# A change to a kernel

A Trainium2 kernel in raw Bass. Each change is traced through the code before it is run; then its result is given, and at the end why.

## The inputs

From the reference program:

~~~python
D_MODEL = 1024
BATCH = 1
SEQ = 256
DEPTH = 2
DEC_BATCH = 8
DEC_SEQ = 1
PAST_LEN = 1024
PAGE_SIZE = 128
HEAD_DIM = 128
ROPE_THETA = 500000.0
EPS = 1e-6
QBLK = 128
NEG = -1e30
N_EVEN = (DEPTH + 1) // 2
N_ODD = DEPTH // 2
A_HEADS = 4
A_QK_DIM = HEAD_DIM // 2
A_WIDTH = A_HEADS * HEAD_DIM
B_HEADS = 4
B_WIDTH = B_HEADS * HEAD_DIM
IDX_HEADS = 4
IDX_DIM = 64
IDX_TOPK = 256
C_HEADS = 4
C_WIDTH = C_HEADS * HEAD_DIM
CMP_BLK = 32
CMP_STRIDE = 16
CMP_HIDDEN = 256
SEL_BLK = 64
N_SEL = 16
C_WINDOW = 512
FORCE_BONUS = 1e4
D_PAIRS = ((128, 1), (512, 4), (2048, 16))
D_HEADS = 4
D_WIDTH = D_HEADS * HEAD_DIM
EVEN_SPLITS = (A_WIDTH, A_WIDTH, A_WIDTH, A_WIDTH, B_WIDTH, HEAD_DIM, HEAD_DIM, B_WIDTH, IDX_HEADS * IDX_DIM, IDX_DIM, IDX_HEADS)
E_EVEN = sum(EVEN_SPLITS)
ODD_SPLITS = (C_WIDTH, HEAD_DIM, HEAD_DIM, HEAD_DIM, HEAD_DIM, HEAD_DIM, HEAD_DIM, 3 * C_HEADS, C_WIDTH) + (D_WIDTH,) * (3 * len(D_PAIRS)) + (D_WIDTH,)
E_ODD = sum(ODD_SPLITS)
~~~

The reference program's inputs, by name, type and shape:

~~~text
x_prompt: float32 [1, 256, 1024]
x_sample: float32 [8, 1, 1024]
cache_a_k: float32 [1, 80, 128, 4, 2, 64]
cache_a_v: float32 [1, 80, 128, 4, 128]
cache_b_k: float32 [1, 80, 128, 128]
cache_b_v: float32 [1, 80, 128, 128]
cache_b_idx: float32 [1, 80, 128, 64]
cache_c_cmp_k: float32 [1, 80, 128, 128]
cache_c_cmp_v: float32 [1, 80, 128, 128]
cache_c_sel_k: float32 [1, 80, 128, 128]
cache_c_sel_v: float32 [1, 80, 128, 128]
state_c_win_k: float32 [1, 8, 512, 128]
state_c_win_v: float32 [1, 8, 512, 128]
state_d_k0: float32 [1, 8, 128, 4, 128]
state_d_v0: float32 [1, 8, 128, 4, 128]
state_d_k1: float32 [1, 8, 512, 4, 128]
state_d_v1: float32 [1, 8, 512, 4, 128]
state_d_k2: float32 [1, 8, 1024, 4, 128]
state_d_v2: float32 [1, 8, 1024, 4, 128]
page_table: int32 [8, 8]
pre_norm: float32 [2, 1024]
post_norm: float32 [2, 1024]
w_in_even: float32 [1, 1024, 3652]
w_out_even: float32 [1, 1024, 1024]
diff_lambda: float32 [1, 4, 64]
w_in_odd: float32 [1, 1024, 6924]
w_out_odd: float32 [1, 1024, 1024]
cmp_pos: float32 [1, 2, 32, 128]
cmp_w1: float32 [1, 2, 32, 128, 256]
cmp_w2: float32 [1, 2, 256, 128]
~~~

## The kernel

This version passes the check below. Parts that the changes do not touch are left out, as marked.

~~~python
import math
from contextlib import ExitStack
import numpy as np
import concourse.bass as bass
from concourse import mybir
F32 = mybir.dt.float32
I32 = mybir.dt.int32
ALU = mybir.AluOpType
ACT = mybir.ActivationFunctionType
AX = mybir.AxisListType
D = 1024
KT = D // 128
HD = 128
H = 4
# ... lines 15 to 20 left out
EPS = 1e-6
NEG = -1e30
BIG = 3e38
TOK = ((0, 128), (128, 128), (256, 8))
# ... lines 25 to 30 left out
PAIRS = ((128, 1), (512, 4), (2048, 16))
# ... lines 32 to 34 left out
NC_S, NC_P = 63, 15
# ... lines 36 to 45 left out
    at = 0
# ... lines 47 to 57 left out
        at, n = CONST[name]
# ... lines 59 to 113 left out
    at = 1804
# ... lines 115 to 136 left out
    return sum(n for _, n in CHUNKS[l][i])
# ... lines 138 to 149 left out
    for _ in range(n):
# ... lines 151 to 153 left out
def even_order():
# ... lines 155 to 158 left out
        b, half = products.pop(0)
# ... lines 160 to 216 left out
    side = {0: [values.pop(0)], 2: [("a_norm", 0)], 4: [("a_norm", 1)], 7: [("second", 0, 0)], 8: [("second", 0, 1)], 10: [("kc_turn",)], 12: [("mixed", 0, 0), ("turn_mix", 0, 0)],
            13: [("spread", "a"), ("kept",)], 14: [("mixed", 0, 1), ("turn_mix", 0, 1), ("a_norm", 2), ("own_mask",)],
# ... lines 219 to 228 left out
        order += side.get(i, [])
    assert not keys
    order += [("gelu", 1, 0), ("out_rows", 0, 0, 0), ("turn", "b"), ("gelu", 1, 1), ("out_rows", 0, 0, 1),
              ("turn_new", "b")]
# ... lines 233 to 239 stand in the diff
def odd_order():
    dec = ([("query", "c"), ("cmp_scores",), ("cmp_turn",), ("cmp_values",), ("spread", "cmp"), ("key", "c")]
           + shared("c") + [("key", "w")] + shared("w") + [("d_scores",), ("d_turn",)]
           + [("d_values", g, s) for g in range(3) for s in range(2)] + [("d_new_values",), ("spread", "d")])
# ... lines 244 to 246 left out
    extra = {1: [("turn_x", 1, 2), ("decode_rows", 1, 0)],
# ... lines 248 to 256 left out
    for gap in range(30):
        i, t = gap // 2, gap % 2
        if i <= LAST[1]:
            if gap == 1:
                order += [("turn_x", 1, 1), ("xn", 1, 2)]
# ... lines 262 to 273 left out
        order += [("score_d", *products[gap], 1)] if gap in products else []
        order += extra.get(gap, [])
        units_at(order, gap, starts)
        if t and i in GATED[1]:
            order.append(("gate", 1, i))
# ... lines 279 to 286 stand in the diff
    def __init__(self, full, free, view, banks):
        self.full, self.free, self.view, self.banks = full, free, view, banks
        self.made = self.read = 0
    def claim(self, k=1):
        at = self.made % self.banks
        assert at + k <= self.banks
        self.made += k
        self.filling = self.view[:, at * 512:(at + k) * 512]
        return max(0, self.made - self.banks)
    def arrive(self, k=1):
        at = self.read % self.banks
        self.read += k
        self.reading = self.view[:, at * 512:(at + k) * 512]
# ... lines 300 to 302 left out
def build(nc, ins, outs):
    ctx = ExitStack()
    with ctx:
# ... lines 306 to 308 left out
        def sem(name):
            if name not in sems:
                sems[name] = ctx.enter_context(nc.semaphore(name))
            return sems[name]
# ... lines 313 to 319 left out
        Z = sb("Z", [128, 3 * E_ODD])
# ... lines 321 to 323 left out
        X = sb("X", [128, 3, D])
        NW = sb("NW", [128, D])
        PD = sb("PD", [128, 2048])
# ... lines 327 to 339 left out
        KTs = NW[:, :].rearrange("p (a b) -> p a b", a=4)
        SRC = SA[0:32, 128:192]
        kept_blocks = PD[0:8, 1024:2048]
# ... lines 343 to 345 left out
        HR = [SM[:, 0, 0:512], PD[:, 0:512]]
        HS = PD[0:8, 512:1024]
# ... lines 348 to 360 left out
        stat = sb("stat", [128, 80])
# ... lines 362 to 369 left out
        psum = ctx.enter_context(nc.psum_tensor("psum", [128, 8 * 512], F32))
        T = Ring(sem("T_full"), sem("T_free"), psum[:, 0:1024], 2)
        S = Ring(sem("S_full"), sem("S_free"), psum[:, 1024:2048], 2)
        P = Ring(sem("P_full"), sem("P_free"), psum[:, 2048:3072], 2)
# ... lines 374 to 380 left out
        Y = [Z[:, R0 + t * D:R0 + (t + 1) * D] for t in range(3)]
# ... lines 382 to 385 left out
        squared = Z[:, R0 + 5120:R0 + 6144]
# ... lines 387 to 409 left out
        def weights(name, parts, at=None):
# ... lines 411 to 417 left out
        def projection(l, i):
            parts, at = [], 0
            for c, n in CHUNKS[l][i]:
                src = w_in[l][0].rearrange("(k p) n -> p k n", p=128)[:, :, c:c + n]
# ... lines 422 to 424 left out
        def output_weights(l, slots):
            for c, at in zip((0, 1), slots):
                src = w_out[l][0].rearrange("(k p) n -> p k n", p=128)[:, :, c * 512:(c + 1) * 512]
# ... lines 428 to 430 left out
        for kv in (0, 1):
            for half in (1, 0):
                src = ins["cmp_w1"][0, kv, half * 16:half * 16 + 16].rearrange("r d h -> d r h")
# ... lines 434 to 438 left out
        def halves(cache, half, bs, n):
# ... lines 440 to 442 left out
        def d_part(kv, g, j):
            src = ins[f"state_d_{kv}{g}"][0].rearrange("b (n j) h e -> n j b (h e)", j=PAIRS[g][1])[:, 0]
# ... lines 445 to 513 left out
        level, seen, marks, latest = {}, {}, {}, [None, 0]
        def count(s, by=1):
            level[s.name] = level.get(s.name, 0) + by
            latest[:] = [s, level[s.name]]
            return level[s.name]
        def due(who, name, k=1):
            seen[who, name] = seen.get((who, name), 0) + k
            return seen[who, name]
        def mark(name, s, value):
            marks[name] = (s, value)
        def release(name, s, value):
            released[name] = (s, value)
# ... lines 526 to 528 left out
        copied = {}
# ... lines 530 to 587 left out
        OUTS = {0: [], 1: []}
# ... lines 589 to 620 left out
        def moved(name, n):
            src, dst = ins["state_" + name], outs["s_" + name]
# ... lines 623 to 633 left out
        def stream(eng, name, parts):
# ... lines 635 to 638 left out
            for part in parts:
                if part[0] == "w":
                    _, src, n, total, at = part
                    eng.dma_start(ap(slot[:, at:at + 1], [total, KT], [1, n]), src).then_inc(arrived, 16)
                elif part[0] == "full":
                    _, src = part
                    a, b = src.shape[1:]
                    eng.dma_start(ap(slot[:, 0:1], [b, a], [1, b]), src).then_inc(arrived, 16)
                elif part[0] == "rows":
                    _, src, n = part
# ... lines 649 to 668 left out
        def _(pe):
# ... lines 670 to 685 left out
            def to_xT(what, view_of, t):
                n = TOK[t][1]
                pe.wait_ge(sem(what), due("pe", what))
# ... lines 689 to 695 left out
            def turn_x(l, t):
                if (l, t) == (0, 0):
                    pe.wait_ge(sem("ident_in"), 16)
                to_xT("xn", lambda k: PD[:, k * 128:(k + 1) * 128], t)
                mark(("xn_read", l, t), T.full, T.made)
                if (l, t) == (0, 2):
                    release("turn_x0", T.full, T.made)
            def turn_mix(l, t):
# ... lines 704 to 721 left out
            def rows(l, i, t):
                pe.wait_ge(*arrival[f"win{l}_{i}"])
                prompt_rows(t, slot_of(f"win{l}_{i}"), chunk_width(l, i))
                copied[l, i, t] = (P.filling, P.made)
            def decode_rows(l, i):
                decode_rows_of(slot_of(f"win{l}_{i}"), chunk_width(l, i))
                release(f"win{l}_{i}", P.full, P.made)
                copied[l, i, 2] = (P.filling, P.made)
# ... lines 730 to 735 stand in the diff
            def cache(kv, b):
                name = f"rows{kv}_{b // 2}"
                pe.wait_ge(*arrival[name])
                slot = slot_of(name)
                for rq in range(2):
# ... lines 741 to 746 left out
                if b % 2:
                    release(name, T.full, T.made)
                turned["rows", kv] = T.made
            def compress(kv, r):
# ... lines 751 to 757 left out
                if r == 0:
                    pe.wait_ge(sem("tail_set"), due("pe", "tail_set"))
# ... lines 760 to 765 left out
                if r == CB - 1:
                    last.then_inc(sem("w1_used"), 1)
                    release(name, sem("w1_used"), kv + 1)
                    mark(("upper_done", kv), sem("w1_used"), kv + 1)
                if r == BLK_ORDER[-1]:
                    last.then_inc(P.full, 2)
                    release(name, P.full, P.made)
            def second(kv, j):
                if j == 0:
                    pe.wait_ge(sem("gelu"), due("pe", "gelu"))
# ... lines 776 to 783 left out
            def kc_turn():
                pe.wait_ge(sem("kc_roped"), due("pe", "kc_roped"))
# ... lines 786 to 1155 left out
            def d_turn():
                pe.wait_ge(sem("dec_probs"), due("pe", "dec_probs"))
# ... lines 1158 to 1163 left out
            def d_values(g, j):
                if g == 0 and j == 0:
                    pe.wait_ge(sem("dec_pd"), due("pe", "dec_pd"))
# ... lines 1167 to 1171 left out
                for b in range(4 * j, 4 * j + 4):
                    c = 32 * (b % 4)
                    last = mm(DB.filling[c:c + 32, :], PD[0:n, g * 256 + b * 32:g * 256 + b * 32 + 32],
# ... lines 1175 to 1177 left out
                release(name, sem("dv_used"), 2 * g + j + 1)
            def d_new_values():
                pe.wait_ge(P.free, copied[1, LAST[1], 2][1])
# ... lines 1181 to 1185 left out
            stages = dict(index=do_index, pos=pos, turn_x=turn_x, turn_mix=turn_mix, rows=rows, decode_rows=decode_rows,
                          out_rows=out_rows, out_decode_rows=out_decode_rows, cache=cache, compress=compress, second=second,
# ... lines 1188 to 1199 left out
        def _(eng):
            act = nc.scalar.activation
            copy = nc.scalar.copy
            asked = []
            def t_copy(dst, src):
                copy(dst, src).then_inc(T.free, 1)
                eng.wait_ge(T.free, count(T.free))
            def t_arrive():
                eng.wait_ge(T.full, T.arrive())
# ... lines 1209 to 1217 stand in the diff
            def xn(l, t):
                if l == 0:
                    if t == 0:
                        eng.wait_ge(sem("stat_zero"), 1)
                    eng.wait_ge(sem(f"x_in{t}"), 16)
                else:
                    eng.wait_ge(sem("x_next"), due("act", "x_next"))
                norm(t, X[:, t, :], squared if l else PD[:, 1024:2048])
            def to_xT(t):
                n = TOK[t][1]
# ... lines 1228 to 1234 left out
            def turn_x(l, t):
                to_xT(t)
            def turn_mix(l, t):
                to_xT(t)
            def set_end(kv):
                copy(ap(rowsT[:, 512:513], [PLANE, 16]), posT[:, kv * CB + 16:kv * CB + 32])\
                    .then_inc(sem("act_chain"), 1)
                eng.wait_ge(sem("act_chain"), count(sem("act_chain")))
# ... lines 1243 to 1246 left out
            def do_lam():
                eng.wait_ge(sem("lam_in"), 1)
                act(lam[:, 2:4], lam[:, 0:2], ACT.Exp).then_inc(sem("lam_exp"), 1)
                eng.wait_ge(sem("lam_exp"), count(sem("lam_exp")))
            def settle(l, i, t):
                eng.wait_ge(sem("gated"), due("act", "gated"))
                eng.sem_inc(P.free, 1)
                count(P.free)
            def copy_z(l, i, t):
# ... lines 1256 to 1260 left out
                n = TOK[t][1]
# ... lines 1262 to 1264 left out
                pp = P.reading
                if at:
                    signal = sem("act_chain") if w else P.free
                    copy(z[:, c:c + at], pp[0:n, 0:at]).then_inc(signal, 1)
                    eng.wait_ge(signal, count(signal))
                if w:
                    act(z[:, c + at:c + at + w], pp[0:n, at:at + w], ACT.Tanh, scale=0.5).then_inc(sem("gate_tanh"), 1)
                    eng.wait_ge(sem("gate_tanh"), count(sem("gate_tanh")))
                    if l:
                        settle(l, i, t)
                mark(("z", l, i, t), P.free, level[P.free.name])
                if (l, i) == (1, 2):
                    g = z[:, ZO["gl"]:ZO["gl"] + 12]
                    act(g, g, ACT.Tanh, scale=0.5).then_inc(sem("gl_tanh"), 1)
                    eng.wait_ge(sem("gl_tanh"), count(sem("gl_tanh")))
            def rows(l, i, t):
                copy_z(l, i, t)
            def quarters(z, n, signal):
                q = n // 4
                for g in range(4):
                    s = signal if g == 3 else sem("act_chain")
                    copy(z[0:8, g * q:(g + 1) * q], P.reading[32 * g:32 * g + 8, 0:q]).then_inc(s, 1)
                    eng.wait_ge(s, count(s))
            def decode_rows(l, i):
# ... lines 1289 to 1295 left out
                mark(("z", l, i, 2), P.free, level[P.free.name])
                if (l, i) == (1, 2):
                    g = z[0:8, ZO["gl"]:ZO["gl"] + 12]
                    act(g, g, ACT.Tanh, scale=0.5).then_inc(sem("gl_tanh"), 1)
                    eng.wait_ge(sem("gl_tanh"), count(sem("gl_tanh")))
            def gate(l, i):
# ... lines 1302 to 1304 left out
                quarters(z[:, c:c + n], n, sem("act_chain"))
                if level.get("gate_tanh_s"):
                    eng.wait_ge(sem("gate_used"), level["gate_tanh_s"])
                for g in range(at // 128, 4):
                    s = sem("gate_tanh_s") if g == 3 else sem("act_chain")
                    act(GS[:, g * 128 - at:g * 128 - at + 128], P.reading[32 * g:32 * g + 8, 0:128], ACT.Tanh, scale=0.5)\
                        .then_inc(s, 1)
# ... lines 1312 to 1334 stand in the diff
                    t_copy(ap(rowsT[:, rq * 4 * PLANE + b * 64:rq * 4 * PLANE + b * 64 + 1],
                              [PLANE, 4], [8 * PLANE, 2], [1, 64]),
                           ap(tp[:, 0:1], [128, 4], [1, 2], [2, 64]))
            def compress(kv, r):
                if r == CB - 1:
                    eng.wait_ge(*marks["upper_done", kv])
                    copy(ap(rowsT[:, 511:512], [PLANE, 16]), posT[:, kv * CB:kv * CB + 16]).then_inc(sem("tail_set"), 1)
                    eng.wait_ge(sem("tail_set"), count(sem("tail_set")))
            def hidden_copy(kv, hp, step, n, out, free, banks):
                for h in range(2):
                    signal, by = (free, banks) if h else (sem("act_chain"), 1)
                    act(out[h], hp[:, h * step:h * step + n], ACT.Identity, bias=bias1[:, kv, h:h + 1]).then_inc(signal, by)
                    eng.wait_ge(signal, count(signal, by))
                eng.sem_inc(sem("hid"), 1)
                count(sem("hid"))
            def hid_out(kv):
                eng.wait_ge(P.full, P.arrive(2))
                hp = P.reading
                copy(bias1[:, kv, :], ap(hp[:, 511:512], [512, 2])).then_inc(sem("act_chain"), 1)
                eng.wait_ge(sem("act_chain"), count(sem("act_chain")))
# ... lines 1355 to 1357 left out
            def gelu(kv, part):
                if part == 1:
                    eng.wait_ge(sem("gelu_in"), due("act", "gelu_in"))
                    act(hid2[kv], hid2[kv], ACT.Tanh, scale=GELU_C).then_inc(sem("gelu_tanh"), 1)
                    eng.wait_ge(sem("gelu_tanh"), count(sem("gelu_tanh")))
# ... lines 1363 to 1366 left out
            def do_prep(l, k):
                p = preps[l][k]
                tp = t_arrive()
                if p["after"] is not None:
                    eng.wait_ge(*marks["qk", p["after"]])
                if (l, k) == (0, 0):
                    eng.wait_ge(*marks["index_scores"])
                w = 128 * len(p["blocks"])
                t_copy(QK[0:p["rows"], p["slot"], 0:w], tp[0:p["rows"], 0:w])
            def scores(n):
                u = units[n]
                nk = u["nk"]
                eng.wait_ge(*marks["softened", n])
                for m in range(u["maps"]):
                    x = SM[:, n % 2, m * nk:(m + 1) * nk]
                    signal = sem("act_chain")
                    if m == u["maps"] - 1:
                        signal = sem("exp_a" if u["kind"] == "a" else "probs")
                    act(x, x, ACT.Exp, scale=-1.0, bias=stat[:, (n % 2) * 4 + m:(n % 2) * 4 + m + 1],
                        accum_out=stat[:, 64 + (n % 4) * 4 + m:65 + (n % 4) * 4 + m]).then_inc(signal, 1)
                    eng.wait_ge(signal, count(signal))
            def probs(n):
                u = units[n]
                blocks = u["pmaps"] * u["kt"]
                for i0 in range(0, blocks, 4):
                    k = min(4, blocks - i0)
                    tp = t_arrive()
                    if i0 == 0 and n:
                        eng.wait_ge(*marks["o", n - 1])
# ... lines 1396 to 1426 left out
            def dec_exp(rows, n, x):
                eng.wait_ge(sem("dec_scaled"), due("act", "dec_scaled"))
                act(x[0:rows, 0:n], x[0:rows, 0:n], ACT.Exp, scale=-1.0, bias=stat[0:rows, 20:21],
                    accum_out=stat[0:rows, 21:22]).then_inc(sem("dec_exp"), 1)
# ... lines 1431 to 1443 left out
                        signal = T.free if j else sem("act_chain")
# ... lines 1445 to 1450 left out
                    signal = T.free if j else sem("act_chain")
# ... lines 1452 to 1497 left out
            def cmp_turn():
# ... lines 1499 to 1501 left out
                    .then_inc(sem("act_chain"), 1)
                eng.wait_ge(sem("act_chain"), count(sem("act_chain")))
                t_copy(SA[0:NC_S, 96:128], tp[0:NC_S, 0:32])
                eng.sem_inc(sem("imp_T"), 1)
                count(sem("imp_T"))
                eng.sem_inc(sem("dec_pd"), 1)
                count(sem("dec_pd"))
            def d_scores():
                dec_exp(32, 387, SR[1])
            def d_turn():
                tp = t_arrive()
                eng.wait_ge(sem("pd_zero"), due("act", "pd_zero"))
                for g in range(3):
                    n = DN[g]
                    signal = T.free if g == 2 else sem("act_chain")
                    copy(ap(PD[0:n, g * 256:g * 256 + 1], [36, NB], [1, H]),
                         ap(tp[0:n, g * 32:g * 32 + 1], [4, NB], [1, H])).then_inc(signal, 1)
                    eng.wait_ge(signal, count(signal))
                dec_new(32, 3, "dec_pd")
            stages = dict(xn=xn, turn_x=turn_x, turn_mix=turn_mix, pos=pos, lam=do_lam, rows=rows,
                          decode_rows=decode_rows, out_rows=out_rows, out_decode_rows=out_decode_rows, norm_y=norm_y,
# ... lines 1523 to 1532 left out
        def _(eng):
            V = nc.vector
            tt, ts, stt = V.tensor_tensor, V.tensor_scalar, V.scalar_tensor_tensor
            mul, add, sub = ALU.mult, ALU.add, ALU.subtract
            step = sem("dve_chain")
            def wait_own(s, by=1):
                eng.wait_ge(s, count(s, by))
            def rope_of(x, heads, stride, half, table):
# ... lines 1541 to 1553 left out
                tt(hi, hi, ap(RT[0:n, 0:1], [w, heads], [1, half]), add).then_inc(step, 1)
                wait_own(step)
            def gelu_in(hx, x2):
                eng.wait_ge(sem("hid"), due("dve", "hid"))
                for x, y in zip(hx, x2):
                    tt(y, x, x, mul).then_inc(step, 1)
                    wait_own(step)
                    ts(y, y, 0.044715, 1.0, mul, add).then_inc(step, 1)
# ... lines 1562 to 1564 left out
                eng.sem_inc(sem("gelu_in"), 1)
                count(sem("gelu_in"))
            def gelu_out(hx, x2):
                eng.wait_ge(sem("gelu_tanh"), due("dve", "gelu_tanh"))
                for x, y in zip(hx, x2):
                    ts(y, y, 1.0, 0.5, add, mul).then_inc(step, 1)
                    wait_own(step)
                    tt(x, x, y, mul).then_inc(step, 1)
# ... lines 1573 to 1584 stand in the diff
                tt(x, r, r, mul).then_inc(step, 1)
                wait_own(step)
                tt(x, x, ms, mul).then_inc(step, 1)
                wait_own(step)
                ts(x, x, -0.5, 1.5, mul, add).then_inc(step, 1)
                wait_own(step)
                tt(r, r, x, mul).then_inc(step, 1)
                wait_own(step)
                return r
            def xn(l, t):
                r = norm(t)
                n = TOK[t][1]
                if t:
                    eng.wait_ge(*marks["xn_read", l, t - 1])
                eng.wait_ge(sem("pre_in"), 16 * (l + 1))
                stt(PD[0:n, 0:1024], X[0:n, t, :], r, NWP[0:n, :], mul, mul).then_inc(sem("xn"), 1)
# ... lines 1601 to 1613 stand in the diff
                eng.wait_ge(sem("const_in"), 16)
                V.tensor_copy(ap(RT[0:8, 128:129], [2, 64], [1, 2]), ap(C("e64", 8)[:, 0:1], [1, 64], [0, 2]))\
                    .then_inc(step, 1)
                wait_own(step)
                eng.wait_ge(sem("table_in"), 16)
# ... lines 1619 to 1622 left out
                ts(at, O.reading[:, 0:8], float(SUB), C("sub"), mul, add).then_inc(O.free, 1)
# ... lines 1624 to 1626 left out
                for half in range(2):
                    ts(index2[:, half, :], at, 2.0, float(half), mul, add).then_inc(sem("index"), 1)
                    wait_own(sem("index"))
            def do_lam():
                eng.wait_ge(sem("extra_in"), 48)
                for j in range(2):
                    V.tensor_tensor_reduce(out=RT[:, 128:192], in0=lamr[:, j * 128:j * 128 + 64],
                                           in1=lamr[:, j * 128 + 64:j * 128 + 128], scale=1.0, scalar=0.0,
                                           op0=mul, op1=add, accum_out=lam[:, j:j + 1]).then_inc(step, 1)
                    wait_own(step)
                eng.sem_inc(sem("lam_in"), 1)
# ... lines 1638 to 1640 left out
                ts(lam[:, 5:6], lam[:, 4:5], LAM_INIT, -1.0, add, mul).then_inc(step, 1)
                wait_own(step)
                ts(coef[:, 0:1], C("mone", 64), lam[0:64, 5:6], None, mul).then_inc(step, 1)
                wait_own(step)
                tt(coef[:, 1:2], coef[:, 0:1], C("mzero", 64), add).then_inc(step, 1)
                wait_own(step)
            def after_copy(l, i, t):
                n = TOK[t][1]
                z = zt[l][t][0:n]
                if i in GATED[l] and t < 2:
                    at, w = GATED[l][i]
                    eng.wait_ge(sem("gate_tanh"), due("dve", "gate_tanh"))
                    g = z[:, CHUNK_Z[l][i] + at:CHUNK_Z[l][i] + at + w]
                    ts(g, g, 1.0, 0.5, add, mul).then_inc(step, 1)
                    wait_own(step)
                    tt(g, g, copied[l, i, t][0][0:n, at:at + w], mul).then_inc(sem("gated"), 1)
                    wait_own(sem("gated"))
                for name, heads, stride, half in ROPED[l].get(i, ()):
                    eng.wait_ge(*marks["z", l, i, t])
# ... lines 1660 to 1662 left out
                    eng.sem_inc(sem("roped"), 1)
                    count(sem("roped"))
                if (l, i) == (1, 2):
                    eng.wait_ge(sem("gl_tanh"), due("dve", "gl_tanh"))
                    g = z[:, ZO["gl"]:ZO["gl"] + 12]
                    ts(g, g, 1.0, 0.5, add, mul).then_inc(step, 1)
                    wait_own(step)
            def gated(l, i):
                at, w = GATED[l][i]
                eng.wait_ge(sem("gate_tanh_s"), due("dve", "gate_tanh_s"))
                c = CHUNK_Z[l][i] + at
                g = zt[l][2][0:8, c:c + w]
                ts(GS[:, 0:w], GS[:, 0:w], 1.0, 0.5, add, mul).then_inc(step, 1)
# ... lines 1676 to 1678 left out
                if i == LAST[l]:
                    eng.sem_inc(sem("z_done"), 1)
# ... lines 1681 to 1684 left out
            def scores(n):
# ... lines 1686 to 1692 left out
                for m in range(u["maps"]):
# ... lines 1694 to 1697 left out
                    V.tensor_tensor_reduce(out=out, in0=scored, in1=u["mask"], scale=-u["scale"], scalar=BIG,
                                           op0=add, op1=ALU.min,
                                           accum_out=stat[:, (n % 2) * 4 + m:(n % 2) * 4 + m + 1]).then_inc(signal, by)
# ... lines 1701 to 1870 left out
            def head_rows(l, wide, bank, banks=1):
                eng.wait_ge(bank.full, bank.arrive(banks))
                src = ap(bank.reading[:, 0:1], [128 if wide else 0, H], [1, 128])
# ... lines 1874 to 1907 left out
            def score_a(b, half):
# ... lines 1909 to 1916 left out
                V.tensor_reduce(ap(SA[:, half * 256 + b * 8:half * 256 + b * 8 + 1], [64, 4], [1, 8]),
                                ap(slot[:, 0:1], [512, 4], [64, 8], [1, 64]), AX.X, add).then_inc(sem("scored"), 1)
                wait_own(sem("scored"))
            def new_a():
                zs = zt[0][2]
                for m in (0, 1):
# ... lines 1923 to 1926 left out
                    V.tensor_reduce(small[0:8, 32 + 4 * m:36 + 4 * m], ap(RT[0:8, 0:1], [64, 4], [1, 64]), AX.X, add)\
                        .then_inc(signal, 1)
                    wait_own(signal)
            def own_a():
                eng.wait_ge(DB.full, DB.arrive())
                V.tensor_tensor_reduce(out=small[0:64, 0:8], in0=DB.reading[0:64, 0:8], in1=C("hm64", 64), scale=1.0,
                                       scalar=0.0, op0=mul, op1=add, accum_out=small[0:64, 11:12]).then_inc(DB.free, 1)
                wait_own(DB.free)
            def a_scores(half):
                eng.wait_ge(DB.full, DB.arrive())
                ts(SRA[:, half * 512:(half + 1) * 512], DB.reading[0:64, :], -0.125, None, mul).then_inc(DB.free, 1)
# ... lines 1938 to 1941 left out
                tt(stat[0:64, 22:23], stat[0:64, 22:23], coef[:, 1:2], mul).then_inc(step, 1)
                wait_own(step)
                ts(SRA[:, 0:1025], SRA[:, 0:1025], stat[0:64, 22:23], None, mul).then_inc(step, 1)
                wait_own(step)
                dec_new(64, [1024], C("bm64", 64), SRA)
                V.memset(PD[:, :], 0.0).then_inc(step, 1)
                wait_own(step)
            def a_turn():
                eng.wait_ge(sem("pair_in"), 1)
                tt(ap(PD[:, 0:1], [256, ROWS], [36, NB], [1, H]), ap(SA[:, 0:1], [64, ROWS], [8, NB], [2, H]),
                   ap(SA[:, 1:2], [64, ROWS], [8, NB], [2, H]), add).then_inc(step, 1)
                wait_own(step)
                tt(PNT[:, 1, 0:32], ap(PNT[:, 0, 0:1], [2, 32]), ap(PNT[:, 0, 1:2], [2, 32]), add)\
# ... lines 1955 to 1959 left out
            def a_norm(t):
                n = TOK[t][1]
                o, r = zt[0][t][0:n, ZE["qa"]:ZE["qa"] + 512], stat[0:n, 24 + 4 * t:28 + 4 * t]
                for h in range(H):
                    oh = o[:, 128 * h:128 * h + 128]
                    V.tensor_tensor_reduce(out=RT[0:n, 0:128], in0=oh, in1=oh, scale=1.0, scalar=0.0, op0=mul, op1=add,
                                           accum_out=r[:, h:h + 1]).then_inc(step, 1)
                    wait_own(step)
                ts(r, r, 1.0 / HD, EPS, mul, add).then_inc(sem("a_squares"), 1)
                wait_own(sem("a_squares"))
                eng.wait_ge(sem("a_rms"), due("dve", "a_rms"))
                V.reciprocal(r, stat[0:n, 44:48]).then_inc(step, 1)
                wait_own(step)
                ts(r, r, 1.0 - LAM_INIT, None, mul).then_inc(step, 1)
# ... lines 1974 to 1979 left out
                wait_own(step)
            def mixed(l, t):
                eng.sem_inc(sem("mix"), 1)
                count(sem("mix"))
            def out_rows(l, c, t):
# ... lines 1985 to 1990 stand in the diff
                tt(g, g, zt[1][t][0:n, ZO["qc"]:ZO["qc"] + 512], mul).then_inc(sem("mix"), 1)
                wait_own(sem("mix"))
            def gelu(kv, part):
                (gelu_out if part else gelu_in)([hid[kv]], [hid2[kv]])
            def second(kv, j):
                eng.wait_ge(O.full, O.arrive())
                o = O.reading
                dst = VC[0:NC_S, 4 * j:4 * j + 4, :] if kv else kc_rows[0:NC_S, j * 512:(j + 1) * 512]
                src = ap(o[0:NC_S, 0:1], [HD, 4], [1, HD]) if kv else o[0:NC_S, :]
                V.tensor_copy(dst, src).then_inc(O.free, 1)
                wait_own(O.free)
                if (kv, j) == (0, 1):
                    rope_of(kc_rows[0:NC_S, 0:1], NB, HD, 16, C("ropec", NC_S))
                    eng.sem_inc(sem("kc_roped"), 1)
            def fold(kv, half):
                eng.wait_ge(O.full, O.arrive())
                o = O.reading
# ... lines 2008 to 2011 left out
                else:
                    tt(part, part, o[:, 0:CH], add).then_inc(O.free, 1)
                    wait_own(O.free)
                    eng.sem_inc(sem("hid_partials"), 1)
# ... lines 2016 to 2019 left out
            def second_prompt(kv):
                eng.wait_ge(O.full, O.arrive())
                dst = VCp[0:NC_P, :] if kv else BM[0:NC_P, 128:256]
                V.tensor_copy(dst, O.reading[0:NC_P, 0:128]).then_inc(O.free, 1)
                wait_own(O.free)
                if kv == 0:
                    rope_of(BM[0:NC_P, 128:129], 1, HD, 16, C("ropecp", NC_P))
                    eng.sem_inc(sem("kcp_roped"), 1)
            def score_d(g, j, half):
# ... lines 2029 to 2032 left out
                for b in range(2 * half, 2 * half + 2):
                    eng.wait_ge(S.full, S.arrive())
                    k = slot[0:n, b * 512:(b + 1) * 512]
                    tt(k, k, S.reading[0:n, :], mul).then_inc(S.free, 1)
# ... lines 2037 to 2039 left out
                V.tensor_reduce(SA[0:n, g * 32 + 16 * j:g * 32 + 16 * j + 16],
                                ap(slot[0:n, 0:1], [128, 16], [1, 128]), AX.X, add).then_inc(sem("scored"), 1)
                wait_own(sem("scored"))
            def cmp_scores():
                eng.wait_ge(DB.full, DB.arrive())
                ts(SRC[:, 0:NC_S], DB.reading[0:32, 0:NC_S], -(HD ** -0.5), None, mul).then_inc(DB.free, 1)
                wait_own(DB.free)
                dec_soft(32, NC_S, HD ** -0.5, 0, None, SRC)
                ts(SRC[:, 0:NC_S], SRC[:, 0:NC_S], stat[0:32, 22:23], None, mul).then_inc(sem("dec_probs"), 1)
                wait_own(sem("dec_probs"))
                zero_pd()
            def cmp_turn():
                eng.wait_ge(sem("imp_T"), 1)
                V.tensor_reduce(small[0:NC_S, 24:32], ap(SA[0:NC_S, 96:97], [4, NB], [1, H]), AX.X, add)\
# ... lines 2054 to 2067 left out
            def d_scores():
                for g in range(3):
# ... lines 2070 to 2072 left out
                    V.tensor_reduce(small[0:8, 32 + 4 * g:36 + 4 * g], ap(HR[1][0:8, 0:1], [128, H], [1, 128]),
                                    AX.X, add).then_inc(step, 1)
                    wait_own(step)
                eng.sem_inc(sem("own_d"), 1)
                eng.wait_ge(O.full, O.arrive())
                tt(ap(small[0:32, 0:1], [4, 3], [1, H]), ap(O.reading[0:32, 0:1], [4, 3], [1, H]),
                   ap(C("hm32", 32)[:, 0:1], [0, 3], [1, H]), mul).then_inc(O.free, 1)
                wait_own(O.free)
                V.tensor_reduce(small[0:32, 12:15], ap(small[0:32, 0:1], [4, 3], [1, H]), AX.X, add).then_inc(step, 1)
# ... lines 2082 to 2085 left out
                s = DB.reading
                for g in range(3):
                    signal = DB.free if g == 2 else step
                    ts(SR[1][0:32, g * 128:g * 128 + DN[g]], s[0:32, g * 128:g * 128 + DN[g]], -(HD ** -0.5),
# ... lines 2090 to 2092 left out
                ts(SR[1][0:32, 0:387], SR[1][0:32, 0:387], stat[0:32, 22:23], None, mul).then_inc(step, 1)
# ... lines 2094 to 2098 left out
            V.memset(stat[:, :], 0.0).then_inc(sem("stat_zero"), 1)
# ... lines 2100 to 2104 left out
            stages = dict(xn=xn, norm_y=norm_y, index=do_index, lam=do_lam, rows=rows, decode_rows=decode_rows,
# ... lines 2106 to 2110 left out
                          out_rows=out_rows, mix=mix, gelu=gelu, second=second, fold=fold, hidden=hidden,
# ... lines 2112 to 2117 left out
        def _(sp):
            sp.dma_start(X[:, 0, :], ins["x_prompt"][0, 0:128, :]).then_inc(sem("x_in0"), 16)
            sp.dma_start(C("ident"), ins["const"][:, 0:128]).then_inc(sem("ident_in"), 16)
            def load_norm(dst, name, l, s):
                w = ins[name][l]
                sp.dma_start(dst, bass.AP(w.tensor, w.offset, [[0, 128], [1, D]])).then_inc(sem(s), 16)
            load_norm(NWP, "pre_norm", 0, "pre_in")
            page = ins["page_table"]
            sp.dma_start(table[:, :], bass.AP(page.tensor, page.offset, [[1, NPG], [NPG, NB]]),
                         allow_slow_non_contiguous=True).then_inc(sem("table_in"), 16)
            sp.dma_start(X[:, 1, :], ins["x_prompt"][0, 128:256, :]).then_inc(sem("x_in1"), 16)
            sp.dma_start(X[0:8, 2, :], ins["x_sample"].rearrange("b o d -> b (o d)")).then_inc(sem("x_in2"), 16)
            sp.dma_start(const[:, 128:N_CONST], ins["const"][:, 128:N_CONST]).then_inc(sem("const_in"), 16)
            for name, queue, parts in items:
                if queue == "sp":
                    stream(sp, name, parts)
                if name == "win0_0":
                    sp.dma_start(W2[:, :, :, :].rearrange("p k h d -> p (k h) d"),
                                 ins["cmp_w2"][0].rearrange("k (h p) d -> p (k h) d", p=128)).then_inc(sem("extra_in"), 16)
                    sp.dma_start(posr, ins["cmp_pos"][0].rearrange("k r d -> (k r) d")).then_inc(sem("extra_in"), 16)
                    sp.dma_start(lamr, bass.AP(ins["diff_lambda"].tensor, ins["diff_lambda"].offset, [[0, 128], [1, 256]]))\
                        .then_inc(sem("extra_in"), 16)
                if name == "w1s0_0":
# ... lines 2141 to 2149 stand in the diff
                    sp.wait_ge(sem("roped"), n_roped)
                    for out, src in OUTS[1][0:EARLY1]:
                        sp.dma_start(out, src).then_inc(sem("out0"), 16)
                if name == "wout1_1":
                    sp.wait_ge(*marks["keys_used", "w", TILES["w"] - 1])
                    load_norm(NW[:, :], "post_norm", 1, "post_in")
# ... lines 2156 to 2168 stand in the diff
        def _(pool):
            pool.wait_ge(sem("index"), 3)
            moves = list(MOVES)
            for name, queue, parts in items:
                if queue == "pool":
                    stream(pool, name, parts)
                    for _ in range(MOVED_AFTER.get(name, MOVED_AFTER.get(name[:2], 0))):
                        if moves:
                            dst, src = moves.pop(0)
                            pool.dma_start(dst, src).then_inc(sem("moved"), 16)
            for dst, src in moves:
                pool.dma_start(dst, src).then_inc(sem("moved"), 16)
# ... lines 2181 to 2185 left out
def out_shapes():
    seq, dec = 256, NB
    o = [("y_prompt", (1, seq, D)), ("y_sample", (dec, 1, D))]
# ... lines 2189 to 2204 left out
def kernel(**inputs):
# ... lines 2206 to 2208 left out
    arrays, ins, outs = {}, {}, {}
    for name in NAMES + ("const",):
        a = constants() if name == "const" else np.ascontiguousarray(inputs[name])
        arrays[f"in_{name}"] = a
        ins[name] = nc.dram_tensor(f"in_{name}", a.shape, mybir.dt.from_np(a.dtype), kind="ExternalInput").ap()
    shapes = out_shapes()
    for name, shape in shapes:
        outs[name] = nc.dram_tensor(f"out_{name}", shape, F32, kind="ExternalOutput").ap()
    build(nc, ins, outs)
    r = run_bass_kernel_spmd(nc, [arrays], core_ids=[0])
    return tuple(r.results[0][f"out_{name}"] for name, _ in shapes)
~~~

## The check

Each version is built for the chip and then run in the instruction-level simulator with its race detector on. The run must end, and the outputs must be finite and agree with the reference within bounds. A version can fail by a data race, a semaphore race, a deadlock, NaN or inf, wrong values, a read of memory that it has not written, or a refusal by the build. The simulator fills memory that was never written with NaN and refuses most reads of bytes that still belong to an earlier tile.

## Change 1, to the kernel above

~~~diff
--- before.py
+++ after.py
@@ -233,7 +233,7 @@
     order += [("values", "b", s) for s in range(3)]
     order += [("out_rows", 0, 1, 0), ("values", "b", 3), ("second", 1, 0), ("spread", "b"), ("second", 1, 1),
               ("mixed", 0, 2), ("turn_mix", 0, 2), ("norm_y", 0, 0), ("out_decode_rows", 0, 0), ("xn", 1, 0),
-              ("out_rows", 0, 1, 1), ("out_decode_rows", 0, 1), ("turn_x", 1, 0), ("norm_y", 0, 1), ("xn", 1, 1),
+              ("out_rows", 0, 1, 1), ("norm_y", 0, 1), ("out_decode_rows", 0, 1), ("turn_x", 1, 0), ("xn", 1, 1),
               ("norm_y", 0, 2)]
     assert sum(e[1] for e in order if e[0] == "top") == TOPK_S // 8
     return order
@@ -279,8 +279,9 @@
         decode(order, dec, late)
     assert not dec
     order += [("mix", 0), ("turn_mix", 1, 0), ("mix", 1), ("turn_mix", 1, 1), ("mix", 2), ("out_rows", 1, 0, 0),
-              ("turn_mix", 1, 2), ("out_rows", 1, 1, 0), ("norm_y", 1, 0), ("out_rows", 1, 0, 1), ("out_rows", 1, 1, 1),
-              ("norm_y", 1, 1), ("out_decode_rows", 1, 0), ("out_decode_rows", 1, 1), ("norm_y", 1, 2)]
+              ("turn_mix", 1, 2), ("out_rows", 1, 1, 0), ("norm_y", 1, 0), ("out_rows", 1, 0, 1),
+              ("out_decode_rows", 1, 0), ("out_decode_rows", 1, 1), ("norm_y", 1, 2), ("out_rows", 1, 1, 1),
+              ("norm_y", 1, 1)]
     return order
 ORDER = even_order() + odd_order()
 class Ring:
@@ -730,6 +731,8 @@
             def out_rows(l, c, t):
                 pe.wait_ge(*arrival[f"wout{l}_{c}"])
                 prompt_rows(t, slot_of(f"wout{l}_{c}"), 512)
+                copied["y", l, c, t] = (P.filling, P.made)
+                release(f"wout{l}_{c}", P.full, P.made)
             def out_decode_rows(l, c):
                 decode_rows_of(slot_of(f"wout{l}_{c}"), 512)
                 release(f"wout{l}_{c}", P.full, P.made)
@@ -1209,9 +1212,10 @@
                 return T.reading
             def norm(t, src, scratch):
                 n = TOK[t][1]
-                act(scratch[0:n], src[0:n], ACT.Square, accum_out=stat[0:n, 60 + t:61 + t])\
-                    .then_inc(sem("squares"), 1)
-                eng.wait_ge(sem("squares"), count(sem("squares")))
+                if src is not None:
+                    act(scratch[0:n], src[0:n], ACT.Square, accum_out=stat[0:n, 60 + t:61 + t])\
+                        .then_inc(sem("squares"), 1)
+                    eng.wait_ge(sem("squares"), count(sem("squares")))
                 eng.wait_ge(sem("mean_square"), due("act", "mean_square"))
                 act(stat[0:n, 56 + t:57 + t], stat[0:n, 52 + t:53 + t], ACT.Sqrt).then_inc(sem("rms"), 1)
                 eng.wait_ge(sem("rms"), count(sem("rms")))
@@ -1312,23 +1316,32 @@
                     eng.wait_ge(s, count(s))
                 eng.sem_inc(P.free, 1)
                 count(P.free)
-            def y_copy(l, c, t):
-                n = TOK[t][1]
+            def y_squares(l, c, t):
+                scratch = (PD[:, 1024:2048] if l else squared)[:, c * 512:(c + 1) * 512]
+                at = 60 + t if c else 44 + t
+                signal = sem("squares") if c else sem("y_squared")
                 eng.wait_ge(P.full, P.arrive())
-                pp = P.reading
-                copy(Y[t][0:n, c * 512:(c + 1) * 512], pp[0:n, :]).then_inc(P.free, 1)
-                eng.wait_ge(P.free, count(P.free))
+                act(scratch, P.reading[:, :], ACT.Square, accum_out=stat[:, at:at + 1]).then_inc(signal, 1)
+                eng.wait_ge(signal, count(signal))
+                if c == 0:
+                    y_taken()
+            def y_taken():
+                eng.wait_ge(sem("y_weighted"), due("act", "y_weighted"))
+                eng.sem_inc(P.free, 1)
+                count(P.free)
             def out_rows(l, c, t):
                 if (c, t) == (0, 0):
                     eng.wait_ge(sem("y_free"), l + 1)
                     if l:
                         eng.wait_ge(sem("out0"), 16 * (len(OUTS[0]) + len(OUTS[1])))
-                y_copy(l, c, t)
+                y_squares(l, c, t)
             def out_decode_rows(l, c):
                 eng.wait_ge(P.full, P.arrive())
                 quarters(Y[2][:, c * 512:(c + 1) * 512], 512, P.free)
             def norm_y(l, t):
-                norm(t, Y[t], PD[:, 1024:2048] if l else squared)
+                norm(t, Y[2] if t == 2 else None, PD[:, 1024:2048] if l else squared)
+                if t < 2:
+                    y_taken()
             def cache(kv, b):
                 for rq in range(2):
                     tp = t_arrive()
@@ -1573,12 +1586,19 @@
                     wait_own(step)
                 eng.sem_inc(sem("gelu"), 1)
                 count(sem("gelu"))
-            def norm(t):
+            def norm(t, layer=None):
                 n = TOK[t][1]
                 ms, r, x = (stat[0:n, c + t:c + t + 1] for c in (52, 49, 56))
                 eng.wait_ge(sem("squares"), due("dve", "squares"))
-                ts(ms, stat[0:n, 60 + t:61 + t], 1.0 / D, EPS, mul, add).then_inc(sem("mean_square"), 1)
+                total = stat[0:n, 60 + t:61 + t]
+                if layer is not None:
+                    tt(ms, total, stat[0:n, 44 + t:45 + t], add).then_inc(step, 1)
+                    wait_own(step)
+                    total = ms
+                ts(ms, total, 1.0 / D, EPS, mul, add).then_inc(sem("mean_square"), 1)
                 wait_own(sem("mean_square"))
+                if layer is not None:
+                    y_weight(layer, 1, t)
                 eng.wait_ge(sem("rms"), due("dve", "rms"))
                 V.reciprocal(r, x).then_inc(step, 1)
                 wait_own(step)
@@ -1601,13 +1621,19 @@
                 wait_own(sem("xn"))
             def norm_y(l, t):
                 n = TOK[t][1]
-                r = norm(t)
-                eng.wait_ge(sem("post_in"), 16 * (l + 1))
+                r = norm(t, l if t < 2 else None)
+                if t < 2:
+                    for c in range(1 + l):
+                        cols = slice(c * 512, (c + 1) * 512) if l else slice(0, D)
+                        stt(X[:, t, cols], Y[t][:, cols], r, X[:, t, cols], mul, add).then_inc(sem("x_next"), 1)
+                        wait_own(sem("x_next"))
+                        mark(("x_done", l, t, c), *latest)
+                    return
                 stt(Y[t][0:n], Y[t][0:n], r, NW[0:n, :], mul, mul).then_inc(step, 1)
                 wait_own(step)
                 tt(X[0:n, t, :], X[0:n, t, :], Y[t][0:n], add).then_inc(sem("x_next"), 1)
                 wait_own(sem("x_next"))
-                mark(("x_done", l, t), *latest)
+                mark(("x_done", l, t, 0), *latest)
                 if (l, t) == (0, 2):
                     eng.sem_inc(sem("z_free"), 1)
             def do_index():
@@ -1985,6 +2011,18 @@
                 if (c, t) == (0, 0):
                     eng.sem_inc(sem("y_free"), 1)
                     mark(("mixed", l), sem("y_free"), l + 1)
+                    eng.wait_ge(sem("post_in"), 16 * (l + 1))
+                    if l:
+                        eng.wait_ge(sem("out0"), 16 * (len(OUTS[0]) + len(OUTS[1])))
+                if c == 0:
+                    eng.wait_ge(sem("y_squared"), due("dve", "y_squared"))
+                    y_weight(l, 0, t)
+            def y_weight(l, c, t):
+                pp, made = copied["y", l, c, t]
+                eng.wait_ge(P.full, made)
+                half = slice(c * 512, (c + 1) * 512)
+                tt(Y[t][:, half], pp[:, :], NW[:, half], mul).then_inc(sem("y_weighted"), 1)
+                wait_own(sem("y_weighted"))
             def mix(t):
                 n = TOK[t][1]
                 g = zt[1][t][0:n, ZO["gc"]:ZO["gc"] + 512]
@@ -2141,9 +2179,10 @@
                     sp.wait_ge(sem("z_done"), 1)
                     for out, src in OUTS[0]:
                         sp.dma_start(out, src).then_inc(sem("out0"), 16)
-                if name == "wout0_1":
+                if name == "wout0_0":
                     sp.wait_ge(*marks["keys_used", "b", TILES["b"] - 1])
                     load_norm(NW[:, :], "post_norm", 0, "post_in")
+                if name == "wout0_1":
                     sp.wait_ge(*marks["mixed", 0])
                     load_norm(NWP, "pre_norm", 1, "pre_in")
                 if name == "win1_12":
@@ -2156,13 +2195,14 @@
                     sp.wait_ge(sem("z_done"), 2)
                     for out, src in OUTS[1][EARLY1:]:
                         sp.dma_start(out, src).then_inc(sem("out0"), 16)
-            for t in range(3):
-                sp.wait_ge(*marks["x_done", 1, t])
+            for t, c in ((0, 0), (0, 1), (2, 0), (1, 0), (1, 1)):
+                sp.wait_ge(*marks["x_done", 1, t, c])
                 if t == 2:
                     sp.dma_start(outs["y_sample"].rearrange("b o d -> b (o d)"), X[0:8, 2, :]).then_inc(sem("out1"), 16)
                 else:
-                    sp.dma_start(outs["y_prompt"][0, t * 128:(t + 1) * 128, :], X[:, t, :]).then_inc(sem("out1"), 16)
-            sp.wait_ge(sem("out1"), 48)
+                    sp.dma_start(outs["y_prompt"][0, t * 128:(t + 1) * 128, c * 512:(c + 1) * 512],
+                                 X[:, t, c * 512:(c + 1) * 512]).then_inc(sem("out1"), 16)
+            sp.wait_ge(sem("out1"), 80)
             sp.wait_ge(sem("out0"), 16 * (len(OUTS[0]) + len(OUTS[1])))
             sp.wait_ge(sem("moved"), 16 * len(MOVES))
         @block.gpsimd
~~~

### Trace

1. Hunks in order.
   - Even order: `norm_y 0,1` moves ahead of `out_decode_rows 0,1`.
   - Odd tail: the decode rows and `norm_y 1,2` move ahead of `out_rows 1,1,1`.
   - PE `out_rows`: records `copied["y", l, c, t]` and releases `wout`.
   - ACT `norm`: `src` may be None.
   - ACT `y_copy` becomes `y_squares`/`y_taken`: P banks, `stat` 44+t and 60+t, semaphores `y_squared`, `squares`, `y_weighted`.
   - DVE `norm`: sums two squares and calls `y_weight`.
   - DVE `norm_y`: fused update of X, marks gain a fourth index.
   - DVE `out_rows`: waits, then writes Y as P times NW.
   - SP: post-norm 0 loads at `wout0_0`; five stores to `out1`.

2. P ring, layer 0, two banks. The claims are 1=(0,0,0), 2=(0,0,1), 3=(0,1,0), 4=decode c0, 5=(0,1,1), 6=decode c1, counted from the ring's level here. ACT arrives in the same order.
   - Claims 1 and 2 are freed inside `y_squares` through `y_taken`. Claim 3 is freed only in `norm_y(0,0)`, listed before decode c0.
   - Claim 5 reuses claim 3's bank, and `norm_y(0,0)` precedes it on ACT. Claim 6 reuses claim 4's bank.
   - Could a later free be counted for an earlier bank? `norm_y(0,1)` frees claim 5 before decode c1 frees claim 6, which is what the moved entry secures. Frees stay in claim order.

3. P ring, layer 1. Claims are a=(1,0,0), b=(1,1,0), c=(1,0,1), d=decode 0, e=decode 1, f=(1,1,1). c needs a, freed in its own `out_rows`; d needs b, freed in `norm_y(1,0)` just before; e needs c; f needs d. Frees run a, b, c, d, e, f. No cycle.

4. ACT and DVE handshake at c=0. ACT issues Square, increments `y_squared`, then waits `y_weighted`. DVE waits `y_squared`, then `P.full`, then runs `tt(Y[t][:, half], pp[:, :], NW[:, half], mul)`. Counts are 1 and 1 at (0,0,0), 2 and 2 at (0,0,1). At c=1 ACT increments `squares`; DVE `norm` waits it, writes `mean_square`, then calls `y_weight`. ACT's `norm` waits `mean_square`, does Sqrt, increments `rms`, then waits `y_weighted` at 3. DVE reaches that increment before it waits `rms`, so neither blocks the other.

5. Do ACT and DVE touch one bank together? The Trainium skill's PSUM page says two engines in one bank and quadrant collide, reads included. Square's completion increment precedes DVE's read in both cases, and PE returns only after `P.free`, which ACT raises after `y_weighted`. Closed. The multiply has one PSUM input and one SBUF input, which that page allows.

6. Counts of `squares`. From the layer 0 tail, ACT increments at (0,1,0), `xn(1,0)`, (0,1,1), `xn(1,1)`, `norm_y(0,2)`. DVE waits in `norm_y(0,0)`, `xn(1,0)`, `norm_y(0,1)`, `xn(1,1)`, `norm_y(0,2)`. They pair one to one. In layer 1: `xn(1,2)`, (1,1,0), `norm_y(1,2)`, (1,1,1) against `xn(1,2)` and `norm_y` of 0, 2, 1. They pair too. ACT awaits each increment before the next.

7. `stat` columns. `a_norm` uses 44:48 through `a_rms`; could `y_squares` overwrite column 44 while DVE's `V.reciprocal(r, stat[0:n, 44:48])` reads? All printed `a_norm` entries sit by `side` entry 14; DVE raises `y_free` after them, and ACT waits `y_free` at the first output row. Closed for layer 0. Column 45 follows the same path. Layer 1 uses of 44 and 45 in omitted lines are not visible. Column 60+t is rewritten only after DVE has read it: `xn(1,0)` waits `x_next`, raised after that read.

8. Who writes Y now? DVE, instead of ACT, for `Y[0]` and `Y[1]`. Are older accesses to that part of Z finished? `y_squared` follows all earlier ACT work, the P bank's arrival follows the earlier PE matmuls, and DVE is past its own `mixed` point. For layer 1 the added `out0` wait at (0,0) covers output DMAs reading Z. The full total is awaited, which the Trainium skill's DMA page requires before data may be taken as moved. Closed.

9. NW. DVE first reads it at (0,0) after `post_in` 16*(l+1). In layer 0 the load waits `keys_used` b, so KTs, the alias, is no longer read. Would the load then come too late, giving a cycle? It is issued at `wout0_0`, before SP reaches `wait_ge(*marks["mixed", 0])`, and DVE raises `y_free` before waiting `post_in`. In the order `turn b` stands after (0,0,0); key work precedes `turn b`, and whether all of it precedes (0,0,0) depends on omitted ordering lines. An SP item needed by key b and placed between `wout0_0` and `wout0_1` would also block; the item list is left out.

10. Layer 1 post-norm stays at `wout1_1`, behind `keys_used` w. DVE now needs it at (1,0,0) instead of `norm_y(1,0)`. The load depends on key work w, placed in the odd decode list before the tail, and on `wout1_1`'s slot. The slot's earlier owner is unprinted. No printed line makes it depend on (1,0,0).

11. Scratch. In layer 1 PD 1024:1536 is written at (1,0,0), earlier than before. Printed PD uses by `d_values` end at column 768 and precede `mix`. `HR[1]` ends at 512. In layer 0 `squared` at R0+5120 is now written at (0,0,0), ahead of `gelu(1,1)` and `values b`; whatever else lives there is in omitted lines. The printed Y range, R0 to R0+3072, was already written at that time.

12. Arithmetic. The sum is `stat` 60+t plus 44+t, scaled by 1/D with EPS after `wait_own(step)`. The new X is (y·NW)·r + X, equal to the old form. For t=2 the old form is intact, and Y[2] is covered by `squares`. In layer 0 `x_next` rises once per tile, so `xn(1,t)` waits 1, 2, 3 as `norm_y` 0, 1, 2 give. In layer 1 two increments per prompt tile are marked through `latest`.

13. Stores. SP waits on marks (0,0), (0,1), (2,0), (1,0), (1,1), all defined, in rising `x_next` order. Five DMAs at 16 give 80, as awaited. Each half is marked after its own stt completes.

14. `copied["y", ...]` is taken after `prompt_rows`, as `rows` does, in the PE block printed before DVE's. The `release` in PE `out_rows` is overwritten by the later decode release in layer 0, and in layer 1 the last reader of `wout1_1` is (1,1,1), which releases last. Consistent.

15. Weighing: no printed line yields a fault. The riskiest new access is DVE's read of the P bank in `y_weight`, closed by the `y_squared` or `squares` wait before it and `y_taken` after it. What remains open includes the earlier `squared` write and the omitted item order. The forecast is a pass.

Verdict before the run: it passes the check (chance of passing: 73 in 100).

### Result

The version passed the check. It also gave the right result on a Trainium2 chip.

## Why change 1 passed

A near version failed with a data race:

~~~text
PsumBankConflict: PSUM bank conflict (core 0): DVE READ(psum) and the earlier Activation READ(psum) both use PSUM bank 4, partitions 0-31, and nothing orders them: the earlier instruction is Activation instruction #218 and engine DVE is only synchronized with Activation instructions through #217.
Prior Instruction I-4677 : ACT Activation wait:S[P_full]>=29 out=[dt.float32@Z_set+16076:[[20772, 128], [1, 512]], dt.float32@stat_set+44:[[80, 128], [1, 1]]] in=[dt.float32@psum_set+2048:[[4096, 128], [1, 512]], 0, 1, 0] func=ActivationFunctionType.Square  update:S[act_chain]++1
[cut]
~~~

From that version to this one (the hunks that bear on the fault; 2 others are left out):

~~~diff
--- before.py
+++ after.py
@@ -234,5 +234,5 @@
     order += [("out_rows", 0, 1, 0), ("values", "b", 3), ("second", 1, 0), ("spread", "b"), ("second", 1, 1),
               ("mixed", 0, 2), ("turn_mix", 0, 2), ("norm_y", 0, 0), ("out_decode_rows", 0, 0), ("xn", 1, 0),
-              ("out_rows", 0, 1, 1), ("out_decode_rows", 0, 1), ("turn_x", 1, 0), ("norm_y", 0, 1), ("xn", 1, 1),
+              ("out_rows", 0, 1, 1), ("norm_y", 0, 1), ("out_decode_rows", 0, 1), ("turn_x", 1, 0), ("xn", 1, 1),
               ("norm_y", 0, 2)]
     assert sum(e[1] for e in order if e[0] == "top") == TOPK_S // 8
@@ -1320,8 +1320,11 @@
                 scratch = (PD[:, 1024:2048] if l else squared)[:, c * 512:(c + 1) * 512]
                 at = 60 + t if c else 44 + t
-                signal = sem("squares") if c else sem("act_chain")
+                signal = sem("squares") if c else sem("y_squared")
                 eng.wait_ge(P.full, P.arrive())
                 act(scratch, P.reading[:, :], ACT.Square, accum_out=stat[:, at:at + 1]).then_inc(signal, 1)
                 eng.wait_ge(signal, count(signal))
+                if c == 0:
+                    y_taken()
+            def y_taken():
                 eng.wait_ge(sem("y_weighted"), due("act", "y_weighted"))
                 eng.sem_inc(P.free, 1)
@@ -1338,4 +1341,6 @@
             def norm_y(l, t):
                 norm(t, Y[2] if t == 2 else None, PD[:, 1024:2048] if l else squared)
+                if t < 2:
+                    y_taken()
             def cache(kv, b):
                 for rq in range(2):
@@ -1593,4 +1598,6 @@
                 ts(ms, total, 1.0 / D, EPS, mul, add).then_inc(sem("mean_square"), 1)
                 wait_own(sem("mean_square"))
+                if layer is not None:
+                    y_weight(layer, 1, t)
                 eng.wait_ge(sem("rms"), due("dve", "rms"))
                 V.reciprocal(r, x).then_inc(step, 1)
@@ -2008,4 +2015,8 @@
                     if l:
                         eng.wait_ge(sem("out0"), 16 * (len(OUTS[0]) + len(OUTS[1])))
+                if c == 0:
+                    eng.wait_ge(sem("y_squared"), due("dve", "y_squared"))
+                    y_weight(l, 0, t)
+            def y_weight(l, c, t):
                 pp, made = copied["y", l, c, t]
                 eng.wait_ge(P.full, made)
~~~

It could most easily have broken where ACT's Square and DVE's `tt(Y[t][:, half], pp[:, :], NW[:, half], mul)` read the same P bank. `P.full` lets both engines in, so it orders neither against the other.

The near version's message names that pair. The Square has `P_full` >= 29, reads psum+2048 (bank 4, the first P bank) and puts its sum in `stat` column 44, so c=0, t=0; its scratch in Z marks layer 0. It raised `act_chain`. The DVE read had waited on `P.full`, and was ordered with Activation only through #217; the Square is #218.

The passing version raises `y_squared` at c=0, and DVE runs `eng.wait_ge(sem("y_squared"), due("dve", "y_squared"))` before `y_weight`. At c=1 `y_weight` stands in `norm`, after the wait on `squares` that the Square raises. `y_taken` frees the bank only after `y_weighted`, and `norm_y` 0,1 before `out_decode_rows` 0,1 keeps frees in claim order.

The deciding rule, two engines on one bank and quadrant with reads against reads included, is in the message and in the Trainium skill's PSUM page, which measured the collision on trn2. The near version on a chip: not run.

The trace in hindsight. The forecast was right. Step 5 decided it: Square's increment precedes DVE's read for c=0 and c=1, and PE returns only after `P.free`. The claim and free orders in steps 2 and 3 recount correctly.

Step 11 is false in "The printed Y range, R0 to R0+3072, was already written at that time": at (0,0,0) the old `y_copy` wrote only `Y[t][0:n, c * 512:(c + 1) * 512]`, that is R0 to R0+512. It also leaves out the alias `kept_blocks = PD[0:8, 1024:2048]`.

Steps 7, 9, 10 and 11 rested partly on left-out lines: layer 1 uses of `stat` 44 and 45, item order, the slot of `wout1_1`, the early `squared` write. The pass under the race detector settles these doubts for the simulator; the chip run shows only a right result.

To carry over. When a change makes a second engine read a PSUM bank and quadrant that another engine still reads, check for a wait that shows the first read complete, such as one on the first reader's own completion increment; the producer's semaphore does not order two readers, and on trn2 the PSUM page counts reads against reads as a collision.
